# Sliding-window attention and gating, then a routed mixture-of-experts, with layer norms

A Trainium2 kernel in Tile, and a series of changes to it. Each change is traced through the code, then its result is given.

`phase_a` and `phase_b` compute projections, attention over two key blocks, gating, the first norm and the router; `rank` then sorts the experts by load into slots whose capacities are in `CAP`. `moe` walks a list `pieces` of weight halves in one software-pipelined loop: `load` fetches a piece on `nc.sync` `LD` trips ahead, `hi` on ScalarE and `lo` on VectorE split it into two fp16 parts `LA` trips ahead, and `multiply` runs its matmuls. `glu1` to `glu5` and `down` drain PSUM one trip later, and `combine` adds the weighted rows to `acc` by an indirect DMA. `run` builds under `tc.manual_schedule()`, so each engine's stream follows the code, while the semaphores and the slot waits are added automatically. `rescue` recomputes in fp32 what the fp16 range or the capacities did not cover, and `final` applies the second norm.

## The inputs

The reference program's inputs, by name, type and shape:

~~~text
x: float32 [1, 1024, 1024]
w_in: float32 [1, 1024, 1792]
b_in: float32 [1, 1792]
sinks: float32 [1, 8]
ln_v_g: float32 [1, 512]
ln_v_b: float32 [1, 512]
w_spatial: float32 [1, 8, 128, 128]
b_spatial: float32 [1, 8, 128]
w_out: float32 [1, 1024, 1024]
b_out: float32 [1, 1024]
ln1_g: float32 [1, 1024]
ln1_b: float32 [1, 1024]
w_router: float32 [1, 1024, 32]
b_router: float32 [1, 32]
w_gate: float32 [1, 32, 1024, 1024]
b_gate: float32 [1, 32, 1024]
w_up: float32 [1, 32, 1024, 1024]
b_up: float32 [1, 32, 1024]
w_down: float32 [1, 32, 1024, 1024]
b_down: float32 [1, 32, 1024]
ln2_g: float32 [1, 1024]
ln2_b: float32 [1, 1024]
~~~

## The kernel

This version passes the check below. Parts that the changes do not touch are left out, as marked.

~~~python
import math
from contextlib import ExitStack
import concourse.bass as bass
import concourse.tile as tile
from concourse import mybir
from concourse._compat import with_exitstack
F32 = mybir.dt.float32
F32R = mybir.dt.float32r
F16 = mybir.dt.float16
I32 = mybir.dt.int32
AF = mybir.ActivationFunctionType
OP = mybir.AluOpType
AX = mybir.AxisListType
PSUM = bass.MemoryType.PSUM
DRAM = bass.MemoryType.DRAM
S, D, NB = 1024, 1024, 8
ALPHA = 2.0 ** 0.25
EPS = 1e-5
NEG = -1e30
SENT = -3.0e38
BIG = 3.0e38
NE = 32
LIMIT = 7.0
HS, WS, ZS = 2.0 ** 4, 2.0 ** 10, 2.0 ** 8
G2S = 2.0 ** 11
CAP = [256, 244, 216, 204, 192, 186, 180, 172, 164, 160, 154, 150, 148, 144, 140, 136,
       132, 130, 126, 124, 120, 118, 114, 110, 106, 104, 102, 98, 96, 92, 88, 80]
ORDER = [r for i in range(NE // 2) for r in (i, NE - 1 - i)]
CAP = [CAP[r] for r in ORDER]
NFL = NE * 12
class Layer:
    def __init__(self, tc, ctx, a):
        self.tc, self.nc, self.a = tc, tc.nc, a
        self.base = ctx.enter_context(tc.tile_pool(name="base", bufs=1))
        self.dram = ctx.enter_context(tc.tile_pool(name="dram", bufs=1, space=DRAM))
    def consts(self):
        nc, p, a = self.nc, self.base, self.a
        self.iden = p.tile([128, 128], F32, name="iden")
        ones = p.tile([128, 128], F32, name="ones")
        nc.gpsimd.memset(ones, 1.0)
        nc.gpsimd.affine_select(self.iden, ones, pattern=[[-1, 128]], compare_op=OP.is_equal, fill=0.0,
                                base=0, channel_multiplier=1)
        self.amask = p.tile([128, 2, 128], F32, name="amask")
# ... lines 44 to 48 left out
        self.i4 = p.tile([128, 32], F32, name="i4")
# ... lines 50 to 52 left out
        self.mhalf = p.tile([128, 8], F32, name="mhalf")
        nc.gpsimd.memset(self.mhalf, -0.5)
        self.iden16 = p.tile([128, 128], F16, name="iden16")
        nc.gpsimd.tensor_copy(self.iden16, self.iden)
        self.ones16 = p.tile([128, 128], F16, name="ones16")
        nc.gpsimd.memset(self.ones16, 1.0)
        self.below = p.tile([128, 128], F16, name="below")
        nc.gpsimd.affine_select(self.below, self.ones16, pattern=[[1, 128]], compare_op=OP.is_gt, fill=0.0,
                                base=0, channel_multiplier=-1)
        self.iota1 = p.tile([128, 256], F16, name="iota1")
        nc.gpsimd.iota(self.iota1, pattern=[[1, 256]], base=1, channel_multiplier=0,
                       allow_small_or_imprecise_dtypes=True)
        self.dummy = p.tile([128, 2], F32, name="dummy")
# ... lines 66 to 68 left out
        self.tri = p.tile([96, 32], F32, name="tri")
        self.ibd = p.tile([96, 96], F32, name="ibd")
# ... lines 71 to 75 left out
        self.ecol = p.tile([32, 1], F16, name="ecol")
        nc.gpsimd.iota(self.ecol, pattern=[[1, 1]], base=0, channel_multiplier=1,
                       allow_small_or_imprecise_dtypes=True)
        self.LG = p.tile([128, NB, 36], F32, name="LG")
        nc.gpsimd.memset(self.LG, SENT)
        self.T8 = p.tile([128, NB, 8], F32, name="T8")
        nc.gpsimd.memset(self.T8, SENT)
        self.M = p.tile([128, NB, NE], F16, name="M")
        self.cum = p.tile([128, NB + 1, NE], F16, name="cum")
        nc.gpsimd.memset(self.cum[:, 0], 0.0)
        self.TS = p.tile([96, NB, 128], F16, name="TS")
        self.FH = p.tile([128, NB], F32, name="FH")
        self.htab = self.dram.tile([S + 128, 2 * D], F16, name="htab")
        self.h32 = self.dram.tile([S + 128, D], F32, name="h32")
        self.acc = self.dram.tile([S + 128, D], F32, name="acc")
    def load_consts_a(self):
        nc, p, a = self.nc, self.keep, self.a
        self.bT = p.tile([128, 9], F32, name="bT")
        nc.gpsimd.dma_start(self.bT, a["b_t"])
        self.sink = p.tile([128, 8], F32, name="sink")
        nc.gpsimd.dma_start(self.sink, a["sink"].to_broadcast([128, 8]))
    def row(self, pool, name, n, eng=None):
        t = pool.tile([128, n], F32, name=name)
        (eng or self.nc.gpsimd).dma_start(t, self.a[name].to_broadcast([128, n]))
        return t
    def phase_a(self):
# ... lines 102 to 105 left out
        self.q = p.tile([128, 4, S], F32, name="q")
        self.kbd = p.tile([128, 2, S], F32, name="kbd")
        self.v = p.tile([128, NB, 128], F32, name="v")
        self.u = p.tile([128, 4, S], F32, name="u")
        self.g = p.tile([128, NB, 512], F32, name="g")
        nc.gpsimd.memset(self.kbd[0:64, 1], 0.0)
        nc.gpsimd.memset(self.kbd[64:128, 0], 0.0)
        zero = pa.tile([128, S], F32, name="zero")
        nc.gpsimd.memset(zero, 0.0)
        nc.gpsimd.dma_start(self.htab[S:], zero.bitcast(F16))
        nc.gpsimd.dma_start(self.h32[S:], zero)
        nc.gpsimd.dma_start(self.acc[S:], zero)
        xh, xl = {}, {}
        def load_x(h):
            xr = pa.tile([128, 8, 512], F32, name="raw", bufs=1)
            for k in range(0, 8, 2):
                nc.sync.dma_start(xr[:, k:k + 2], a["x_t"][h, :, k:k + 2])
            return xr
        def split_x(h, xr, k):
            t = pa.tile([128, 512], F32R, name="xh", bufs=10)
            nc.scalar.activation(t, xr[:, k], AF.Copy)
            xh[h, k] = t
            l = pa.tile([128, 512], F32R, name="xl", bufs=10)
            nc.vector.tensor_sub(l, xr[:, k], t.bitcast(F32))
            xl[h, k] = l
        def load_w(pc):
            kind, c0, n = pc
            if kind == "T":
                w = pa.tile([128, 8, 128 * n], F32, name="rw", bufs=2)
                for i in range(n):
                    nc.sync.dma_start(w[:, :, 128 * i:128 * i + 128], a["w_t"][c0 + i])
            else:
                w = pa.tile([128, 8, 320], F32, name="rw", bufs=2)
                nc.sync.dma_start(w, a["w_m"][c0])
            return w
        def split_w(pc, w):
            n = w.shape[2]
            wh = pa.tile([128, 8, n], F32R, name="wh", bufs=2)
            wl = pa.tile([128, 8, n], F32R, name="wl", bufs=2)
            for k in range(0, 8, 4):
                nc.scalar.activation(wh[:, k:k + 4], w[:, k:k + 4], AF.Copy)
                nc.vector.tensor_sub(wl[:, k:k + 4], w[:, k:k + 4], wh[:, k:k + 4].bitcast(F32))
            return wh, wl
        PIECES = [("T", 0, 2), ("T", 2, 2), ("T", 4, 1), ("M", 0, 0), ("M", 1, 0), ("T", 5, 2), ("T", 7, 2)]
        seq = [(h, pc) for h in range(2) for pc in PIECES]
        self.bvg = self.row(pa, "b_vg", 640)
        self.lvg = self.row(pa, "ln_vg", 512)
        self.lvb = self.row(pa, "ln_vb", 512)
        raw = {0: load_w(PIECES[0])}
        xr = {0: load_x(0)}
        raw[1] = load_w(PIECES[1])
        W = {0: split_w(PIECES[0], raw[0])}
        for k in range(8):
            split_x(0, xr[0], k)
        def t_chunk(h, pc, i, wh, wl):
            c = pc[1] + i
            pt = ps.tile([128, 512], F32, name="pt", bufs=4)
            cs = slice(128 * i, 128 * i + 128)
# ... lines 164 to 176 left out
        def m_block(h, pc, t, wh, wl):
            b = 4 * h + t
            pm = ps.tile([128, 512], F32, name="pt", bufs=4)
            ts = slice(128 * t, 128 * t + 128)
            for k in range(8):
                nc.tensor.matmul(pm[:, :320], xh[h, k][:, ts], wh[:, k], start=(k == 0), stop=False)
                nc.tensor.matmul(pm[:, :320], xl[h, k][:, ts], wh[:, k], start=False, stop=False)
                nc.tensor.matmul(pm[:, :320], xh[h, k][:, ts], wl[:, k], start=False, stop=(k == 7))
            if pc[1] == 0:
                nc.vector.tensor_add(self.v[:, b], pm[:, :128], self.bvg[:, :128])
                nc.vector.tensor_add(self.g[:, b, :192], pm[:, 128:320], self.bvg[:, 128:320])
            else:
                nc.vector.tensor_add(self.g[:, b, 192:], pm[:, :320], self.bvg[:, 320:])
                nc.scalar.activation(self.g[:, b], self.g[:, b], AF.Gelu_apprx_tanh)
                self.ln_v(b)
        for i, (h, pc) in enumerate(seq):
            if i + 1 < len(seq):
                if i + 1 == len(PIECES):
                    split_x(1, xr[1], 0)
                    split_x(1, xr[1], 1)
                W[i + 1] = split_w(seq[i + 1][1], raw.pop(i + 1))
            if i + 2 < len(seq):
                raw[i + 2] = load_w(seq[i + 2][1])
            if i == 1:
                xr[1] = load_x(1)
            wh, wl = W.pop(i)
            if pc[0] == "T":
                for j in range(pc[2]):
                    t_chunk(h, pc, j, wh, wl)
            else:
                for t in range(4):
                    m_block(h, pc, t, wh, wl)
            if i + 1 == len(PIECES):
                for k in range(2, 8):
                    split_x(1, xr[1], k)
    def ln_v(self, b):
        nc, pa = self.nc, self.pa
        g = self.g[:, b].rearrange("p (a d) -> p a d", d=64)
        st = pa.tile([128, 4, 8], F32, name="lnst", bufs=2)
        sq = pa.tile([128, 8, 64], F32, name="lnsq", bufs=2)
        def bc(x):
            return x[:, :, None].to_broadcast([128, 8, 64])
# ... lines 219 to 228 left out
    def phase_b(self):
        tc, nc, a = self.tc, self.nc, self.a
        pb, ps = self.pb, self.psb
        woh = pb.tile([128, 8, D], F32R, name="woh")
        wol = pb.tile([128, 8, D], F32R, name="wol")
        wsT = pb.tile([128, 8, 128], F32, name="wsT")
# ... lines 235 to 238 left out
        bs = pb.tile([128, 4, 128], F32, name="bs")
# ... lines 240 to 244 left out
        wr = pb.tile([128, 8, 32], F32, name="wr")
        nc.gpsimd.dma_start(wr, a["w_r"])
        def wo_piece(n):
            w = pb.tile([128, 8, 128], F32, name="t4k", bufs=3)
            nc.sync.dma_start(w, a["w_o"][n])
            return w
        def wo_split(n, w):
            cs = slice(128 * n, 128 * n + 128)
            nc.scalar.activation(woh[:, :, cs], w, AF.Copy)
            nc.vector.tensor_sub(wol[:, :, cs], w, woh[:, :, cs].bitcast(F32))
        P, ST, MX, XB, H = {}, {}, {}, {}, {}
        def load_xb(b):
            x = pb.tile([128, D], F32, name="xb", bufs=2)
            nc.sync.dma_start(x, a["x"][b])
            nc.scalar.mul(x, x, ALPHA)
            nc.gpsimd.tensor_add(x, x, bout)
            XB[b] = x
        PT, PO, PG, MH, HT, PL, TK = {}, {}, {}, {}, {}, {}, {}
        def scores(b):
# ... lines 264 to 267 left out
            s = P[b] = pb.tile([128, 4, 2, 256], F32, name="s", bufs=1)
            st = ST[b] = pb.tile([128, 5, 8], F32, name="st", bufs=2)
            for c in range(4):
                pp = ps.tile([128, 2, 256], F32, name="psc", bufs=2)
# ... lines 272 to 284 left out
        def weigh(b):
            nk = 256 if b else 128
            s, st = P[b], ST.pop(b)
            nc.vector.tensor_add(st[:, 4], st[:, 3], st[:, 2])
            nc.vector.reciprocal(st[:, 4], st[:, 4])
            for i in range(8):
                nc.vector.tensor_scalar(s[:, i // 2, i % 2, :nk], s[:, i // 2, i % 2, :nk], st[:, 4, i:i + 1], None,
                                        op0=OP.mult)
        def blocks(b):
            return [(0, b - 1), (1, b)] if b else [(0, b)]
        def turn(b):
            s = P.pop(b)
            for i, kb in blocks(b):
                for z in range(2):
                    pp = ps.tile([128, 4, 128], F32, name="pst", bufs=2)
                    for c in range(4):
                        nc.tensor.transpose(pp[:, c], s[:, c, z, 128 * i:128 * i + 128], self.iden)
                    t = PT[b, i, z] = pb.tile([128, 4, 128], F32, name="pT", bufs=4)
                    nc.scalar.copy(t, pp)
        def attend(b):
            mh, ml = MX[b]
            po = ps.tile([128, 4, 128], F32, name="pso", bufs=2)
            n = len(blocks(b))
            for i, kb in blocks(b):
                for z in range(2):
                    nc.tensor.matmul(po[64 * z:64 * z + 64], self.v[:, kb, 64 * z:64 * z + 64], PT.pop((b, i, z)),
                                     start=(i == 0), stop=(i == n - 1))
            nc.scalar.copy(mh[:, 0:4], po)
            nc.vector.tensor_sub(ml[:, 0:4], po, mh[:, 0:4].bitcast(F32))
        def gate(b):
            mh = pb.tile([128, 8, 128], F32R, name="mh", bufs=2)
            ml = pb.tile([128, 8, 128], F32R, name="ml", bufs=2)
            MX[b] = mh, ml
            pg = ps.tile([128, 4, 128], F32, name="pso", bufs=2)
# ... lines 319 to 323 left out
            sg = pb.tile([128, 4, 128], F32, name="sg", bufs=1)
# ... lines 325 to 328 left out
        def out_mm(b, n):
            mh, ml = MX[b]
            cs = slice(512 * n, 512 * n + 512)
            po = PO[b, n] = ps.tile([128, 512], F32, name="psp", bufs=2)
            for k in range(8):
                nc.tensor.matmul(po, mh[:, k], woh[:, k, cs], start=(k == 0), stop=False)
                nc.tensor.matmul(po, ml[:, k], woh[:, k, cs], start=False, stop=False)
                nc.tensor.matmul(po, mh[:, k], wol[:, k, cs], start=False, stop=(k == 7))
        def out_add(b, n):
            x = XB[b]
            cs = slice(512 * n, 512 * n + 512)
            nc.vector.tensor_add(x[:, cs], PO.pop((b, n)), x[:, cs])
            if n == 0:
                HT[b] = pb.tile([128, 2, 6], F32, name="bn", bufs=2), pb.tile([128, 4], F32, name="mv", bufs=2)
            nc.vector.bn_stats(HT[b][0][:, n], x[:, cs])
            if n:
                self.scale1(*HT[b])
        def norm1(b):
            x = XB[b]
            st, mv = HT.pop(b)
            self.scale2(mv)
            nc.scalar.activation(x, x, AF.Identity, scale=mv[:, 2:3], bias=mv[:, 3:4])
            nc.gpsimd.tensor_mul(x, x, l1g)
        def norm2(b):
            h = XB[b]
            nc.vector.tensor_add(h, h, l1b)
            hi = pb.tile([128, 2, D], F16, name="t4k", bufs=3)
# ... lines 356 to 361 left out
            ha = pb.tile([128, D], F32, name="t4k", bufs=3)
            nc.gpsimd.tensor_scalar(ha, h, ALPHA, None, op0=OP.mult)
            nc.sync.dma_start(self.acc[rows], ha)
        def route1(b):
            h = XB.pop(b)
            hT = H[b] = pb.tile([128, 8, 128], F32, name="t4k", bufs=3)
            for n in range(2):
                pp = ps.tile([128, 4, 128], F32, name="pst", bufs=2)
                for c in range(4):
                    k = 4 * n + c
                    nc.tensor.transpose(pp[:, c], h[:, 128 * k:128 * k + 128], self.iden)
                nc.scalar.copy(hT[:, 4 * n:4 * n + 4], pp)
        def route2(b):
            hT = H.pop(b)
            pl = ps.tile([128, 512], F32, name="psc", bufs=2)
            for k in range(8):
                gs = slice(32 * (k % 4), 32 * (k % 4) + 32)
                nc.tensor.matmul(pl[gs, :128], wr[:, k], hT[:, k], start=(k < 4), stop=(k >= 4),
                                 tile_position=(0, 32 * (k % 4)))
            lp = PL[b] = pb.tile([128, 128], F32, name="lp", bufs=1)
            nc.vector.tensor_copy(lp, pl[:, :128])
        def route3(b):
            p2 = ps.tile([128, 512], F32, name="psc", bufs=2)
# ... lines 385 to 387 left out
            t8 = pb.tile([128, 8], F32, name="t8", bufs=2)
            nc.vector.max(t8, lg)
            gt = pb.tile([128, 44], F32, name="gt", bufs=1)
# ... lines 391 to 394 left out
            mr = pb.tile([128, 36], F32, name="mr", bufs=2)
# ... lines 396 to 400 left out
        def route4(b):
            gt, mk = TK.pop(b), self.M[:, b]
            p3 = ps.tile([128, 512], F32, name="psc", bufs=2)
            nc.tensor.matmul(p3[:, :32], self.below, mk, start=True, stop=False)
            nc.tensor.matmul(p3[:, :32], self.ones16, self.cum[:, b], start=False, stop=True)
            nc.vector.reciprocal(gt[:, 34:35], gt[:, 33:34])
            nc.vector.scalar_tensor_tensor(gt[:, 0:32], gt[:, 0:32], gt[:, 34:35], mk, op0=OP.mult, op1=OP.mult)
            sk = TK[b] = pb.tile([128, 96], F16, name="sk", bufs=2)
            nc.vector.tensor_copy(sk[:, 32:64], gt[:, 0:32])
            nc.vector.tensor_sub(gt[:, 0:32], gt[:, 0:32], sk[:, 32:64])
            nc.vector.tensor_scalar(sk[:, 64:96], gt[:, 0:32], G2S, None, op0=OP.mult)
            nc.vector.scalar_tensor_tensor(sk[:, 0:32], p3[:, :32], 1.0, mk, op0=OP.add, op1=OP.mult)
        def route5(b):
            p4 = ps.tile([128, 1024], F16, name="psc", bufs=2)
            nc.tensor.transpose(p4[:96, :128], TK.pop(b), self.iden16)
            nc.vector.tensor_copy(self.TS[:, b], p4[:96, :128])
# ... lines 417 to 419 left out
        for n in range(8):
            wo_split(n, w[n])
            if n + 2 < 8:
                w.append(wo_piece(n + 2))
        weigh(0)
        gate(0)
# ... lines 426 to 429 left out
            def do(f, blk, *x):
                if 0 <= blk < NB:
                    f(blk, *x)
# ... lines 433 to 450 left out
    def rank(self):
        nc, p, ps = self.nc, self.pm, self.psr
        self.V = p.tile([128, NB, NE, 4], F16, name="V")
# ... lines 454 to 456 left out
        self.PP = p.tile([128, NB, NE], F16, name="PP")
        w = p.tile([96, 8], F32, name="rkw")
        row = p.tile([128, NE], F32, name="crow")
        tot = p.tile([128, 3, NE], F16, name="tot")
        nc.vector.tensor_copy(tot, self.cum[:, NB:NB + 1].to_broadcast([128, 3, NE]))
        pr = ps.tile([128, 512], F32, name="pr", bufs=2)
# ... lines 463 to 466 left out
        eq = p.tile([96, NE], F32, name="eq")
        nc.vector.scalar_tensor_tensor(eq, row[:96], w[:, 0:1], self.tri, op0=OP.is_equal, op1=OP.mult)
        nc.vector.scalar_tensor_tensor(eq, row[:96], w[:, 0:1], eq, op0=OP.is_gt, op1=OP.add,
                                       accum_out=w[:, 1:2])
        perm = p.tile([96, 96], F16, name="perm")
        nc.vector.tensor_scalar(perm, self.ibd, w[:, 1:2], None, op0=OP.is_equal)
        cnt = p.tile([32, 1], F16, name="cnt")
        nc.vector.tensor_copy(cnt, w[:32, 0:1])
        pe = ps.tile([128, 512], F32, name="pr", bufs=2)
        nc.tensor.matmul(pe[0:1, 0:32], self.ecol, perm[0:32, 0:32], start=True, stop=True)
        nc.tensor.matmul(pe[0:1, 32:64], cnt, perm[0:32, 0:32], start=True, stop=True)
        self.slot_e = p.tile([1, NE], I32, name="slot_e")
        nc.vector.tensor_copy(self.slot_e, pe[0:1, 0:32])
        self.slot_c = p.tile([1, NE], F32, name="slot_c")
        nc.vector.tensor_copy(self.slot_c, pe[0:1, 32:64])
        for g in range(2):
            pv = ps.tile([128, 4, 128], F32, name="pv", bufs=2)
            for i in range(4):
                nc.tensor.matmul(pv[:, i, :96], self.TS[:, 4 * g + i], perm, start=True, stop=True)
            nc.vector.tensor_copy(self.PP[:, 4 * g:4 * g + 4], pv[:, :, 0:32])
            for i in range(2):
                nc.vector.tensor_copy(self.V[:, 4 * g:4 * g + 4, :, 2 + i], pv[:, :, 32 + 32 * i:64 + 32 * i])
    def moe(self):
        tc, nc, a, pm, ps = self.tc, self.nc, self.a, self.pw, self.psm
        E, BI, IDX, GW, XG, XT, HID, YT = {}, {}, {}, {}, {}, {}, {}, {}
        def subs(j):
            n = CAP[j]
            return [(0, min(n, 128))] + ([(128, n - 128)] if n > 128 else [])
        def onehot(j):
            n = CAP[j]
            oh = OH[j] = pm.tile([128, NB, n], F16, name="oh", bufs=1)
            nc.vector.tensor_tensor(oh, self.iota1[:, None, :n].to_broadcast([128, NB, n]),
                                    self.PP[:, :, j:j + 1].to_broadcast([128, NB, n]), op=OP.is_equal)
        def rows_of(j):
            oh = OH.pop(j)
            pt = ps.tile([128, 512], F32, name="pt", bufs=2)
            for i, (o, m) in enumerate(subs(j)):
                p4 = PT[j, o] = pt[:, 4 * i:4 * i + 4]
                for b in range(NB):
                    nc.tensor.matmul(p4[:m], oh[:, b, o:o + m], self.V[:, b, j], start=(b == 0), stop=(b == NB - 1))
        def index(j):
            for o, m in subs(j):
                t = pm.tile([128, 4], F32, name="ixf", bufs=4)
                nc.vector.tensor_copy(t[:m], PT.pop((j, o))[:m])
                ix = IDX[j, o] = pm.tile([128, 1], I32, name="ix", bufs=10)
                nc.vector.scalar_tensor_tensor(t[:m, 0:1], t[:m, 1:2], self.dummy[:m, 1:2], t[:m, 0:1],
                                               op0=OP.mult, op1=OP.add)
                nc.vector.tensor_scalar(ix[:m], t[:m, 0:1], self.dummy[:m, 0:1], None, op0=OP.add)
                gw = GW[j, o] = pm.tile([128, 1], F32, name="gw", bufs=10)
                nc.vector.scalar_tensor_tensor(gw[:m], t[:m, 3:4], 1.0 / G2S, t[:m, 2:3], op0=OP.mult, op1=OP.add)
        def gather(j):
            for o, m in subs(j):
                x = XG[j, o] = pm.tile([128, 2 * D], F16, name="xg", bufs=4)
                nc.gpsimd.indirect_dma_start(out=x[:m], out_offset=None, in_=self.htab,
                                             in_offset=bass.IndirectOffsetOnAxis(ap=IDX[j, o][:m], axis=0))
        XP = {}
        def xpose(j, o, m):
            if o == 0:
                XT[j] = pm.tile([128, 2, 8, CAP[j]], F16, name="xt", bufs=2)
            x = XG.pop((j, o))
            for z in range(2):
                pt = XP[j, o, z] = ps.tile([128, 8, 128], F16, name="pt", bufs=2)
                for k in range(8):
                    nc.tensor.transpose(pt[:, k, :m], x[:m, z * D + 128 * k:z * D + 128 * k + 128],
                                        self.iden16[:m, :m])
        def xcopy(j, o, m):
            for z in range(2):
                nc.scalar.copy(XT[j][:, z, :, o:o + m], XP.pop((j, o, z))[:, :, :m])
        pieces, at = [], {}
        for s in range(NE + 1):
            if s == NE:
                pieces += [(None, 0, 0)] * 2
            for hf in range(2):
                for kind, j in (("g", s), ("u", s), ("d", s - 1)):
                    if 0 <= j < NE:
                        at[kind, j, hf] = len(pieces)
                        pieces.append((kind, j, hf))
        RAW, W, OH, PT, PG = {}, {}, {}, {}, {}
        nfl = [0]
        self.FL = self.pm.tile([128, NFL], F32, name="FL")
        def load(i):
            if not 0 <= i < len(pieces):
                return
            kind, j, hf = pieces[i]
            if kind is None:
                return
            if j not in E:
                E[j] = nc.sync.value_load(self.slot_e[0:1, j:j + 1], min_val=0, max_val=NE - 1)
                BI[j] = pm.tile([128, 24], F32, name="bi", bufs=3)
                nc.sync.dma_start(BI[j], a["b_e"][bass.ds(E[j], 1)].rearrange("o p c -> p (o c)"))
            src = a["w_" + kind][bass.ds(E[j], 1), hf].rearrange("o p k c -> p (o k) c")
            for z in range(2):
                w = RAW[i, z] = pm.tile([128, 4, 512], F32, name="raw", bufs=6)
                nc.sync.dma_start(w, src[:, 4 * z:4 * z + 4])
        def hi(i, z):
            if z == 0:
                W[i] = pm.tile([128, 2, 8, 512], F16, name="wsp", bufs=4)
            nc.scalar.activation(W[i][:, 0, 4 * z:4 * z + 4], RAW[i, z], AF.Copy, scale=WS)
        def lo(i, z):
            t = W[i][:, :, 4 * z:4 * z + 4]
            nc.vector.scalar_tensor_tensor(t[:, 1], RAW.pop((i, z)), WS, t[:, 0], op0=OP.mult, op1=OP.subtract,
                                           accum_out=self.FL[:, nfl[0]:nfl[0] + 1])
            nfl[0] += 1
        def mm(out, w, x, fc):
            n = 0
            for k in range(8):
                for wz, xz in ((0, 0), (0, 1), (1, 0)):
                    nc.tensor.matmul(out, w[:, wz, k, 128 * fc:128 * fc + 128], x[:, xz, k], start=(n == 0), stop=(n == 23))
                    n += 1
        def bc(t, c0, nf, n):
            return t[:, c0:c0 + nf, None].to_broadcast([128, nf, n])
        def groups(j):
            nf = 4 if CAP[j] <= 128 else 2
            return [(f, nf) for f in range(0, 4, nf)]
        def multiply(i):
            kind, j, hf = pieces[i]
            n = CAP[j]
            w = W.pop(i)
            x = (HID if kind == "d" else XT)[j]
            for f, nf in groups(j):
                pt = ps.tile([128, 512], F32, name="p" + kind, bufs=2)
                pt = PG[kind, j, hf, f] = pt[:, :nf * n].rearrange("p (f n) -> p f n", n=n)
                for q in range(nf):
                    mm(pt[:, q], w, x, f + q)
        GV, UV = {}, {}
        def glu1(j, hf, f, nf):
            n = CAP[j]
            c = 4 * hf + f
            if c == 0:
                HID[j] = pm.tile([128, 2, 8, n], F16, name="hid", bufs=2)
            pg, pu = PG.pop(("g", j, hf, f)), PG.pop(("u", j, hf, f))
            def tmp(nm):
                return pm.tile([128, 512], F32, name=nm, bufs=2)[:, :nf * n].rearrange("p (f n) -> p f n", n=n)
            gv, uv = GV[j, c], UV[j, c] = tmp("gv"), tmp("uv")
            nc.vector.scalar_tensor_tensor(gv, pg, 1.0 / (HS * WS), bc(BI[j], c, nf, n), op0=OP.mult, op1=OP.add)
            nc.vector.tensor_scalar(gv, gv, LIMIT, None, op0=OP.min)
            nc.vector.scalar_tensor_tensor(uv, pu, 1.0 / (HS * WS), bc(BI[j], 8 + c, nf, n), op0=OP.mult, op1=OP.add)
            nc.vector.tensor_scalar(uv, uv, LIMIT, -LIMIT, op0=OP.min, op1=OP.max)
        def glu2(j, c):
            nc.scalar.activation(GV[j, c], GV[j, c], AF.Gelu_apprx_sigmoid)
        def glu3(j, c):
            nc.vector.scalar_tensor_tensor(UV[j, c], UV[j, c], 1.0, GV[j, c], op0=OP.add, op1=OP.mult)
        def glu4(j, c, nf):
            nc.scalar.activation(HID[j][:, 0, c:c + nf], UV[j, c], AF.Copy, scale=ZS)
        def glu5(j, c, nf):
            h = HID[j][:, :, c:c + nf]
            nc.vector.scalar_tensor_tensor(h[:, 1], UV[j, c], ZS, h[:, 0], op0=OP.mult, op1=OP.subtract)
        def down(j, hf, f, nf):
            n = CAP[j]
            c = 4 * hf + f
            if c == 0:
                YT[j] = pm.tile([128, 8, n], F32, name="yt", bufs=1)
            nc.vector.scalar_tensor_tensor(YT[j][:, c:c + nf], PG.pop(("d", j, hf, f)), 1.0 / (ZS * WS),
                                           bc(BI[j], 16 + c, nf, n), op0=OP.mult, op1=OP.add)
        YP = {}
        def turn(j, o, m):
            for g in range(2):
                pt = YP[j, o, g] = ps.tile([128, 4, 128], F32, name="pt", bufs=2)
                for i in range(4):
                    nc.tensor.transpose(pt[:m, i], YT[j][:, 4 * g + i, o:o + m], self.iden)
        def combine(j, o, m):
            y = pm.tile([128, D], F32, name="y", bufs=2)
            for g in range(2):
                nc.scalar.activation(y[:m, 512 * g:512 * g + 512], YP.pop((j, o, g))[:m].rearrange("p a b -> p (a b)"),
                                     AF.Copy, scale=GW[j, o][:m])
            nc.gpsimd.indirect_dma_start(out=self.acc, out_offset=bass.IndirectOffsetOnAxis(ap=IDX[j, o][:m], axis=0),
                                         in_=y[:m], in_offset=None, compute_op=OP.add)
        LA, LD = 2, 4
        n = len(pieces)
        ev = {}
        for j in range(NE):
            t = at["g", j, 0]
            for k, (f, d) in enumerate(((onehot, 11), (rows_of, 10), (index, 9), (gather, 8))):
                ev.setdefault((max(t - d, -6 + k), f.__name__), []).append((f, (j,)))
            for q, (o, m) in enumerate(subs(j)):
                for f in (xpose, xcopy):
                    ev.setdefault((max(t - 3 + q, -2 + q), f.__name__), []).append((f, (j, o, m)))
                for f in (turn, combine):
                    ev.setdefault((at["d", j, 1] + 2 + q, f.__name__), []).append((f, (j, o, m)))
        def run(i, *names):
            for nm in names:
                for f, x in ev.pop((i, nm), []):
                    f(*x)
        for i in range(LD):
            load(i)
        for i in range(-6, n + 4):
            run(i, "index", "turn", "xpose")
            kind, j, hf = pieces[i - 1] if 0 < i <= n else (None, 0, 0)
            gr = groups(j)
            sp = [(i + LA, z) for z in range(2)] if 0 <= i + LA < n and pieces[i + LA][0] else []
            if kind == "u":
                for f, nf in gr:
                    glu1(j, hf, f, nf)
            if kind == "d":
                for f, nf in gr:
                    down(j, hf, f, nf)
            for x in sp:
                hi(*x)
            if kind == "u":
                for f, nf in gr:
                    glu2(j, 4 * hf + f)
            for x in sp[:1]:
                lo(*x)
            if kind == "u":
                for f, nf in gr:
                    glu3(j, 4 * hf + f)
                    glu4(j, 4 * hf + f, nf)
            for x in sp[1:]:
                lo(*x)
            if kind == "u":
                for f, nf in gr:
                    glu5(j, 4 * hf + f, nf)
            run(i, "combine", "xcopy", "onehot", "gather")
            if 0 <= i < n and pieces[i][0]:
                multiply(i)
            run(i, "rows_of")
            if i >= 0:
                load(i + LD)
        assert not ev
    def rescue(self):
        tc, nc, a, pm = self.tc, self.nc, self.a, self.pm
        with tc.tile_pool(name="psq", bufs=1, space=PSUM) as ps:
            bad = pm.tile([128, NFL + NB], F32, name="bad")
            nc.vector.tensor_scalar(bad[:, :NFL], self.FL, 0.0, 0.0, op0=OP.mult, op1=OP.not_equal)
            nc.vector.tensor_scalar(bad[:, NFL:], self.FH, 0.0, 0.0, op0=OP.mult, op1=OP.not_equal)
            bs = pm.tile([128, 1], F32, name="bads")
            nc.vector.tensor_reduce(bs, bad, axis=AX.X, op=OP.max)
            on = pm.tile([128, 128], F32, name="onesf")
            nc.vector.memset(on, 1.0)
            pt = ps.tile([128, 512], F32, name="pa", bufs=1)
            nc.tensor.matmul(pt[:, 0:1], on, bs, start=True, stop=True)
            ok = pm.tile([128, 1], F32, name="okf")
            nc.vector.tensor_scalar(ok, pt[:, 0:1], 0.5, None, op0=OP.is_lt)
            first = pm.tile([128, NE], F32, name="first")
            for j in range(NE):
                nc.vector.memset(first[:, j:j + 1], float(CAP[j]))
            nc.vector.tensor_scalar(first, first, ok, None, op0=OP.mult)
            rest = pm.tile([1, NE], F32, name="rest")
            nc.vector.tensor_sub(rest, self.slot_c, first[0:1])
            flag = pm.tile([1, 4], I32, name="flag")
            most = pm.tile([1, 2], F32, name="most")
# ... lines 708 to 710 left out
            nblk = pm.tile([1, NE], I32, name="nblk")
            nb = pm.tile([1, NE], F32, name="nblkf")
            step = pm.tile([1, NE], F32, name="step")
# ... lines 714 to 720 left out
        with tc.If(some > 0):
            with tc.tile_pool(name="rq", bufs=1) as p, tc.tile_pool(name="psq2", bufs=1, space=PSUM) as ps:
                with tc.If(allr > 0):
                    for b in range(NB):
                        x = p.tile([128, D], F32, name="x", bufs=2)
# ... lines 726 to 728 left out
                with tc.For_i(0, NE, 1) as j:
                    vj = p.tile([128, NB, 4], F16, name="vj")
                    nc.vector.tensor_copy(vj, self.V[:, :, bass.ds(j, 1)].rearrange("p b o c -> p b (o c)"))
                    pj = p.tile([128, NB], F32, name="pj")
                    nc.vector.tensor_copy(pj, self.PP[:, :, bass.ds(j, 1)].rearrange("p b o -> p (b o)"))
                    at = p.tile([128, 1], F32, name="at")
                    nc.vector.tensor_copy(at, first[:, bass.ds(j, 1)])
                    e = nc.sync.value_load(self.slot_e[0:1, bass.ds(j, 1)], min_val=0, max_val=NE - 1)
                    bi = p.tile([128, 24], F32, name="bi")
                    nc.sync.dma_start(bi, a["b_e"][bass.ds(e, 1)].rearrange("o p c -> p (o c)"))
                    nk = nc.values_load(nblk[0:1, bass.ds(j, 1)], min_val=0, max_val=NB)
                    with tc.For_i(0, nk, 1):
                        self.block(p, ps, vj, pj, at, e, bi)
    def block(self, p, ps, vj, pj, at, e, bi):
        nc, a = self.nc, self.a
        io = p.tile([128, 128], F32, name="io")
        nc.vector.tensor_scalar(io, self.iota1[:, :128], at, None, op0=OP.add)
        nc.vector.tensor_scalar(at, at, 128.0, None, op0=OP.add)
        oh = p.tile([128, NB, 128], F16, name="oh")
        for b in range(NB):
            nc.vector.tensor_scalar(oh[:, b], io, pj[:, b:b + 1], None, op0=OP.is_equal)
        pt = ps.tile([128, 512], F32, name="pa", bufs=1)
        for b in range(NB):
            nc.tensor.matmul(pt[:, :4], oh[:, b], vj[:, b], start=(b == 0), stop=(b == NB - 1))
        t = p.tile([128, 4], F32, name="t")
        nc.vector.tensor_copy(t, pt[:, :4])
        ix = p.tile([128, 1], I32, name="ix")
        nc.vector.scalar_tensor_tensor(t[:, 0:1], t[:, 1:2], self.dummy[:, 1:2], t[:, 0:1], op0=OP.mult, op1=OP.add)
        nc.vector.tensor_scalar(ix, t[:, 0:1], self.dummy[:, 0:1], None, op0=OP.add)
        gw = p.tile([128, 1], F32, name="gw")
        nc.vector.scalar_tensor_tensor(gw, t[:, 3:4], 1.0 / G2S, t[:, 2:3], op0=OP.mult, op1=OP.add)
        x = p.tile([128, D], F32, name="xr")
        nc.gpsimd.indirect_dma_start(out=x, out_offset=None, in_=self.h32,
                                     in_offset=bass.IndirectOffsetOnAxis(ap=ix, axis=0))
        def turn(src, name):
            dst = p.tile([128, NB, 128], F32, name=name)
            for g in range(2):
                pp = ps.tile([128, 4, 128], F32, name="pb", bufs=2)
                for i in range(4):
                    nc.tensor.transpose(pp[:, i], src(4 * g + i), self.iden)
                nc.vector.tensor_copy(dst[:, 4 * g:4 * g + 4], pp)
            return dst
        def product(kind, hf, rhs, name):
            w = p.tile([128, 8, 512], F32, name="w", bufs=2)
            nc.sync.dma_start(w, a["w_" + kind][bass.ds(e, 1), hf].rearrange("o p k c -> p (o k) c"))
            pp = ps.tile([128, 4, 128], F32, name=name, bufs=1)
            for f in range(4):
                for k in range(8):
                    nc.tensor.matmul(pp[:, f], w[:, k, 128 * f:128 * f + 128], rhs[:, k], start=(k == 0), stop=(k == 7))
            return pp
        def bc(c):
            return bi[:, c:c + 4, None].to_broadcast([128, 4, 128])
        xT = turn(lambda i: x[:, 128 * i:128 * i + 128], "xT")
        hid = p.tile([128, 8, 128], F32, name="hd")
        for hf in range(2):
            pg = product("g", hf, xT, "pg")
            pu = product("u", hf, xT, "pu")
            gv = p.tile([128, 4, 128], F32, name="gv")
            uv = p.tile([128, 4, 128], F32, name="uv")
# ... lines 788 to 791 left out
            nc.vector.tensor_scalar(uv, uv, LIMIT, -LIMIT, op0=OP.min, op1=OP.max)
            nc.vector.scalar_tensor_tensor(hid[:, 4 * hf:4 * hf + 4], uv, 1.0, gv, op0=OP.add, op1=OP.mult)
        yt = p.tile([128, 8, 128], F32, name="yt")
        for hf in range(2):
            py = product("d", hf, hid, "pg")
            nc.vector.tensor_add(yt[:, 4 * hf:4 * hf + 4], py, bc(16 + 4 * hf))
        y = turn(lambda i: yt[:, i], "yr")
        nc.vector.tensor_scalar(y, y, gw, None, op0=OP.mult)
        nc.gpsimd.indirect_dma_start(out=self.acc, out_offset=bass.IndirectOffsetOnAxis(ap=ix, axis=0),
                                     in_=y.rearrange("p a b -> p (a b)"), in_offset=None, compute_op=OP.add)
    def final(self):
        nc, a, p = self.nc, self.a, self.pf
        l2g = self.row(p, "ln2_g", D)
        l2b = self.row(p, "ln2_b", D)
        for b in range(NB):
            x = p.tile([128, D], F32, name="x", bufs=4)
            nc.sync.dma_start(x, self.acc[128 * b:128 * b + 128])
            self.norm(p, x, l2g, l2b)
            nc.scalar.dma_start(a["out"][128 * b:128 * b + 128], x)
    def scale1(self, st, mv):
        nc = self.nc
        nc.vector.bn_aggr(mv[:, 0:2], st)
        nc.vector.tensor_scalar(mv[:, 1:2], mv[:, 1:2], EPS, None, op0=OP.add)
        nc.gpsimd.tensor_tensor(mv[:, 2:3], mv[:, 1:2], self.mhalf[:, 0:1], op=OP.pow)
    def scale2(self, mv):
        self.nc.vector.tensor_scalar(mv[:, 3:4], mv[:, 0:1], mv[:, 2:3], -1.0, op0=OP.mult, op1=OP.mult)
    def norm(self, p, x, g, b):
        nc = self.nc
        st = p.tile([128, 2, 6], F32, name="bn", bufs=2)
        for n in range(2):
            nc.vector.bn_stats(st[:, n], x[:, 512 * n:512 * n + 512])
        mv = p.tile([128, 4], F32, name="mv", bufs=2)
        self.scale1(st, mv)
        self.scale2(mv)
        nc.scalar.activation(x, x, AF.Identity, scale=mv[:, 2:3], bias=mv[:, 3:4])
        nc.gpsimd.tensor_mul(x, x, g)
        nc.vector.tensor_add(x, x, b)
    def run(self):
        tc = self.tc
        with tc.manual_schedule():
            self.consts()
            with tc.tile_pool(name="keep", bufs=1) as self.keep:
                self.load_consts_a()
                with tc.tile_pool(name="pa", bufs=1) as self.pa, tc.tile_pool(name="psa", bufs=1, space=PSUM) as self.psa:
                    self.phase_a()
                with tc.tile_pool(name="pb", bufs=1) as self.pb, tc.tile_pool(name="psb", bufs=1, space=PSUM) as self.psb:
                    self.phase_b()
            with tc.tile_pool(name="pm", bufs=1) as self.pm:
                with tc.tile_pool(name="psr", bufs=1, space=PSUM) as self.psr:
                    self.rank()
                with tc.tile_pool(name="pw", bufs=1) as self.pw, tc.tile_pool(name="psm", bufs=1, space=PSUM) as self.psm:
                    self.moe()
                self.rescue()
            with tc.tile_pool(name="pf", bufs=1) as self.pf:
                self.final()
@with_exitstack
def hybrid_layer(ctx, tc, a):
    Layer(tc, ctx, a).run()
def lay(x, w_in, b_in, sinks, ln_v_g, ln_v_b, w_spatial, b_spatial, w_out, b_out, ln1_g, ln1_b, w_router, b_router, w_gate, b_gate,
# ... lines 851 to 878 left out
    for g in range(3):
        slots[g, :, g] = ORDER
    d["slots"] = slots.reshape(96, 96)
    d["ln2_g"], d["ln2_b"] = c(ln2_g), c(ln2_b)
    return d
def kernel(**inputs):
    import numpy as np
    import concourse.bacc as bacc
    from concourse.bass_utils import run_bass_kernel_spmd
    arrays = lay(**{k: np.asarray(v) for k, v in inputs.items()})
    nc = bacc.Bacc("TRN2", target_bir_lowering=False, num_devices=1)
    aps = {n: nc.dram_tensor(n, x.shape, mybir.dt.from_np(x.dtype), kind="ExternalInput").ap() for n, x in arrays.items()}
    aps["out"] = nc.dram_tensor("out", (S, D), F32, kind="ExternalOutput").ap()
    with tile.TileContext(nc) as tc:
        hybrid_layer(tc, aps)
    r = run_bass_kernel_spmd(nc, [arrays], core_ids=[0])
    return r.results[0]["out"].reshape(1, S, D)
~~~

## The check

Each version is built for the chip and then run in the instruction-level simulator with its race detector on. The run must end, and the outputs must be finite and agree with the reference within bounds. A version can fail by a data race (a PSUM bank conflict among them), a semaphore race, a deadlock, NaN or inf, wrong values, a read of memory that it has not written, or a refusal by the build. The simulator fills memory that was never written with NaN and refuses most reads of bytes that still belong to an earlier tile. Tile gives a tile its slot at its first write; tiles of one tag take their slots in the order in which the code first writes them, while other ready work may be reordered; a deadlock over slots is found when the kernel is built.

## Change 1, to the kernel above

~~~diff
--- before.py
+++ after.py
@@ -25,6 +25,7 @@
 G2S = 2.0 ** 11
 CAP = [256, 244, 216, 204, 192, 186, 180, 172, 164, 160, 154, 150, 148, 144, 140, 136,
        132, 130, 126, 124, 120, 118, 114, 110, 106, 104, 102, 98, 96, 92, 88, 80]
+XB, WB, RB, GB, LALD = 2, 3, 6, 4, (2, 4)
 ORDER = [r for i in range(NE // 2) for r in (i, NE - 1 - i)]
 CAP = [CAP[r] for r in ORDER]
 NFL = NE * 12
@@ -508,7 +509,7 @@
             for o, m in subs(j):
                 t = pm.tile([128, 4], F32, name="ixf", bufs=4)
                 nc.vector.tensor_copy(t[:m], PT.pop((j, o))[:m])
-                ix = IDX[j, o] = pm.tile([128, 1], I32, name="ix", bufs=10)
+                ix = IDX[j, o] = pm.tile([128, 1], I32, name="ix", bufs=16)
                 nc.vector.scalar_tensor_tensor(t[:m, 0:1], t[:m, 1:2], self.dummy[:m, 1:2], t[:m, 0:1],
                                                op0=OP.mult, op1=OP.add)
                 nc.vector.tensor_scalar(ix[:m], t[:m, 0:1], self.dummy[:m, 0:1], None, op0=OP.add)
@@ -516,7 +517,7 @@
                 nc.vector.scalar_tensor_tensor(gw[:m], t[:m, 3:4], 1.0 / G2S, t[:m, 2:3], op0=OP.mult, op1=OP.add)
         def gather(j):
             for o, m in subs(j):
-                x = XG[j, o] = pm.tile([128, 2 * D], F16, name="xg", bufs=4)
+                x = XG[j, o] = pm.tile([128, 2 * D], F16, name="xg", bufs=GB)
                 nc.gpsimd.indirect_dma_start(out=x[:m], out_offset=None, in_=self.htab,
                                              in_offset=bass.IndirectOffsetOnAxis(ap=IDX[j, o][:m], axis=0))
         XP = {}
@@ -552,7 +553,7 @@
                 return
             if j not in E:
                 E[j] = nc.sync.value_load(self.slot_e[0:1, j:j + 1], min_val=0, max_val=NE - 1)
-                BI[j] = pm.tile([128, 24], F32, name="bi", bufs=3)
+                BI[j] = pm.tile([128, 24], F32, name="bi", bufs=6)
                 nc.sync.dma_start(BI[j], a["b_e"][bass.ds(E[j], 1)].rearrange("o p c -> p (o c)"))
             src = a["w_" + kind][bass.ds(E[j], 1), hf].rearrange("o p k c -> p (o k) c")
             for z in range(2):
@@ -560,7 +561,7 @@
                 nc.sync.dma_start(w, src[:, 4 * z:4 * z + 4])
         def hi(i, z):
             if z == 0:
-                W[i] = pm.tile([128, 2, 8, 512], F16, name="wsp", bufs=4)
+                W[i] = pm.tile([128, 2, 8, 512], F16, name="wsp", bufs=WB)
             nc.scalar.activation(W[i][:, 0, 4 * z:4 * z + 4], RAW[i, z], AF.Copy, scale=WS)
         def lo(i, z):
             t = W[i][:, :, 4 * z:4 * z + 4]
@@ -593,7 +594,7 @@
             n = CAP[j]
             c = 4 * hf + f
             if c == 0:
-                HID[j] = pm.tile([128, 2, 8, n], F16, name="hid", bufs=2)
+                HID[j] = pm.tile([128, 2, 8, n], F16, name=f"hid{j % 2}", bufs=2)
             pg, pu = PG.pop(("g", j, hf, f)), PG.pop(("u", j, hf, f))
             def tmp(nm):
                 return pm.tile([128, 512], F32, name=nm, bufs=2)[:, :nf * n].rearrange("p (f n) -> p f n", n=n)
@@ -631,7 +632,7 @@
                                      AF.Copy, scale=GW[j, o][:m])
             nc.gpsimd.indirect_dma_start(out=self.acc, out_offset=bass.IndirectOffsetOnAxis(ap=IDX[j, o][:m], axis=0),
                                          in_=y[:m], in_offset=None, compute_op=OP.add)
-        LA, LD = 2, 4
+        LA, LD = LALD
         n = len(pieces)
         ev = {}
         for j in range(NE):
~~~

The change puts several buffer counts and the lookahead pair into constants, cuts `wsp` from four slots to three, raises `ix` and `bi`, and splits `hid` into one tag per expert parity. Two things are to be checked: whether three `wsp` slots hold every split piece alive between `hi` and `multiply`, and whether the pools still fit in SBUF with two `hid` tags of two slots each.

`hi` writes a new `wsp` tile for piece i+2 in trip i, since `LALD` gives `LA` = 2. The last reader of a piece is `multiply(i)`, which pops `W[i]` in trip i. When `hi` starts on piece i+2, pieces i and i+1 still await their matmuls, and `multiply(i - 1)` stands in the trip before. Two tiles are waiting and one is being written, so `WB` = 3 slots hold them, and the matmuls that free the third precede the write in the code.

A `wsp` slot is 2 x 8 x 512 fp16 values, 16,384 bytes per partition, and one of them is given back. The slots of a tag have the size of its largest tile. `hid0` serves capacities up to 256, two slots of 8,192 bytes, which is what the single tag took. `hid1` serves ranks 31 down to 16, capacities up to 132: two slots of 4,224 bytes, 8,448 more. Six `ix` slots padded to 32 bytes and three `bi` slots of 96 bytes add 480. `pw` ends 7,456 bytes smaller than in the kernel above.

Verdict: it passes the check.

Result: the version passed the check.

## Change 2, on top of change 1

~~~diff
--- before.py
+++ after.py
@@ -513,7 +513,7 @@
                 nc.vector.scalar_tensor_tensor(t[:m, 0:1], t[:m, 1:2], self.dummy[:m, 1:2], t[:m, 0:1],
                                                op0=OP.mult, op1=OP.add)
                 nc.vector.tensor_scalar(ix[:m], t[:m, 0:1], self.dummy[:m, 0:1], None, op0=OP.add)
-                gw = GW[j, o] = pm.tile([128, 1], F32, name="gw", bufs=10)
+                gw = GW[j, o] = pm.tile([128, 1], F32, name="gw", bufs=16)
                 nc.vector.scalar_tensor_tensor(gw[:m], t[:m, 3:4], 1.0 / G2S, t[:m, 2:3], op0=OP.mult, op1=OP.add)
         def gather(j):
             for o, m in subs(j):
@@ -523,7 +523,7 @@
         XP = {}
         def xpose(j, o, m):
             if o == 0:
-                XT[j] = pm.tile([128, 2, 8, CAP[j]], F16, name="xt", bufs=2)
+                XT[j] = pm.tile([128, 2, 8, CAP[j]], F16, name=f"xt{j % 2}", bufs=XB)
             x = XG.pop((j, o))
             for z in range(2):
                 pt = XP[j, o, z] = ps.tile([128, 8, 128], F16, name="pt", bufs=2)
@@ -534,14 +534,17 @@
             for z in range(2):
                 nc.scalar.copy(XT[j][:, z, :, o:o + m], XP.pop((j, o, z))[:, :, :m])
         pieces, at = [], {}
-        for s in range(NE + 1):
+        for s in range(0, NE + 2, 2):
             if s == NE:
-                pieces += [(None, 0, 0)] * 2
-            for hf in range(2):
-                for kind, j in (("g", s), ("u", s), ("d", s - 1)):
-                    if 0 <= j < NE:
-                        at[kind, j, hf] = len(pieces)
-                        pieces.append((kind, j, hf))
+                pieces.append((None, 0, 0))
+            prev = [("d", s - 2, 0), ("d", s - 2, 1), ("d", s - 1, 0), ("d", s - 1, 1)]
+            for t, (j, hf) in enumerate(((s, 0), (s + 1, 0), (s, 1), (s + 1, 1))):
+                if s == NE and t == 2:
+                    pieces.append((None, 0, 0))
+                for pc in (("g", j, hf), ("u", j, hf), prev[t]):
+                    if 0 <= pc[1] < NE:
+                        at[pc] = len(pieces)
+                        pieces.append(pc)
         RAW, W, OH, PT, PG = {}, {}, {}, {}, {}
         nfl = [0]
         self.FL = self.pm.tile([128, NFL], F32, name="FL")
@@ -553,11 +556,11 @@
                 return
             if j not in E:
                 E[j] = nc.sync.value_load(self.slot_e[0:1, j:j + 1], min_val=0, max_val=NE - 1)
-                BI[j] = pm.tile([128, 24], F32, name="bi", bufs=6)
+                BI[j] = pm.tile([128, 24], F32, name="bi", bufs=3)
                 nc.sync.dma_start(BI[j], a["b_e"][bass.ds(E[j], 1)].rearrange("o p c -> p (o c)"))
             src = a["w_" + kind][bass.ds(E[j], 1), hf].rearrange("o p k c -> p (o k) c")
             for z in range(2):
-                w = RAW[i, z] = pm.tile([128, 4, 512], F32, name="raw", bufs=6)
+                w = RAW[i, z] = pm.tile([128, 4, 512], F32, name="raw", bufs=RB)
                 nc.sync.dma_start(w, src[:, 4 * z:4 * z + 4])
         def hi(i, z):
             if z == 0:
~~~

The change interleaves the pieces of two experts, gives `xt` a tag per parity, raises `gw` to 16 slots, sets `bi` to three, and sizes `raw` by `RB`. Two things are to be checked: whether each `xt` tag frees a slot before `xcopy` fills the next expert of that parity, and whether three `bi` slots cover every expert whose biases `glu1` or `down` still reads when `load` fetches another.

`xcopy` fills `XT[0]` from trip -2, and its last reader is piece 5, `("u", 0, 1)`. `XT[2]` is filled from trip 5 into the second of the `XB` = 2 slots of `xt0`, and `XT[4]` from trip 17. `XT[1]` is last read by piece 7, and `XT[3]` is filled from trip 8. Each `xt` tag has a free slot in time.

`load` writes `BI[j]` with the first piece of expert j. Experts 0 to 3 start at pieces 0, 2, 8 and 11, so `load(11)` in trip 7 writes a fourth `bi` tile while `BI[0]`, `BI[1]` and `BI[2]` hold all three slots. The last reader of `BI[0]` is `down` in trip 14, which needs `multiply(13)` for `("d", 0, 1)`.

Piece 13 is fetched by `load(13)` in trip 9, on `nc.sync`, behind the DMA into `BI[3]`. The Trainium skill, "DMA: Bandwidth & Descriptors", puts the wait on the issuing sequencer ahead of dispatch. The `raw` tiles of pieces 11 to 13 are therefore never fetched, `multiply(13)` never runs, and `BI[0]` never leaves its slot.

Verdict: it deadlocks.

Result: the version deadlocked.

~~~text
DeadlockException: Deadlock detected!
Tile bi_4368 (needed by I-4369, InstDMACopy from kernel.py::560) is waiting for a slot of tag 'bi' (without tag= or offset=, a tile's tag is its name) of pool 'pw' (bufs=3); all of that tag's slots are held by bi_3180, bi_3199, bi_3977.
If the tiles on a line above must be live at the same time, raise bufs= for their tag or give some of them another tag.
  line 896, in kernel: with tile.TileContext(nc) as tc:
~~~

## Change 3, on top of change 1

~~~diff
--- before.py
+++ after.py
@@ -513,7 +513,7 @@
                 nc.vector.scalar_tensor_tensor(t[:m, 0:1], t[:m, 1:2], self.dummy[:m, 1:2], t[:m, 0:1],
                                                op0=OP.mult, op1=OP.add)
                 nc.vector.tensor_scalar(ix[:m], t[:m, 0:1], self.dummy[:m, 0:1], None, op0=OP.add)
-                gw = GW[j, o] = pm.tile([128, 1], F32, name="gw", bufs=10)
+                gw = GW[j, o] = pm.tile([128, 1], F32, name="gw", bufs=16)
                 nc.vector.scalar_tensor_tensor(gw[:m], t[:m, 3:4], 1.0 / G2S, t[:m, 2:3], op0=OP.mult, op1=OP.add)
         def gather(j):
             for o, m in subs(j):
@@ -523,7 +523,7 @@
         XP = {}
         def xpose(j, o, m):
             if o == 0:
-                XT[j] = pm.tile([128, 2, 8, CAP[j]], F16, name="xt", bufs=2)
+                XT[j] = pm.tile([128, 2, 8, CAP[j]], F16, name=f"xt{j % 2}", bufs=XB)
             x = XG.pop((j, o))
             for z in range(2):
                 pt = XP[j, o, z] = ps.tile([128, 8, 128], F16, name="pt", bufs=2)
@@ -534,14 +534,17 @@
             for z in range(2):
                 nc.scalar.copy(XT[j][:, z, :, o:o + m], XP.pop((j, o, z))[:, :, :m])
         pieces, at = [], {}
-        for s in range(NE + 1):
+        for s in range(0, NE + 2, 2):
             if s == NE:
-                pieces += [(None, 0, 0)] * 2
-            for hf in range(2):
-                for kind, j in (("g", s), ("u", s), ("d", s - 1)):
-                    if 0 <= j < NE:
-                        at[kind, j, hf] = len(pieces)
-                        pieces.append((kind, j, hf))
+                pieces.append((None, 0, 0))
+            prev = [("d", s - 2, 0), ("d", s - 2, 1), ("d", s - 1, 0), ("d", s - 1, 1)]
+            for t, (j, hf) in enumerate(((s, 0), (s + 1, 0), (s, 1), (s + 1, 1))):
+                if s == NE and t == 2:
+                    pieces.append((None, 0, 0))
+                for pc in (("g", j, hf), ("u", j, hf), prev[t]):
+                    if 0 <= pc[1] < NE:
+                        at[pc] = len(pieces)
+                        pieces.append(pc)
         RAW, W, OH, PT, PG = {}, {}, {}, {}, {}
         nfl = [0]
         self.FL = self.pm.tile([128, NFL], F32, name="FL")
~~~

The change interleaves the pieces of two experts in `pieces`, gives `xt` a tag per parity with `XB` slots, and raises `gw` to 16 slots. Two things are to be checked: whether the `bi`, `ix` and `gw` slots cover all experts alive at once in the new order, and whether every `d` piece comes after the last `glu5` of its expert and before its `turn`.

For m from 1 to 15, experts 2m and 2m+1 start at pieces 12m-4 and 12m-1. Up to m = 14, `load` writes `BI[2m+3]` in trip 12m+7; `down` reads `BI[2m-1]` until trip 12m+8 and `BI[2m-2]` until 12m+2. Five experts are alive and `bi` has six slots. From m = 2 on, `index(2m+1)` runs in trip 12m-10, while the combines of expert 2m-4 start in trip 12m-9 and those of 2m-5 are over. Six experts are alive. The largest count is at experts 26 to 31, which have 2, 1, 2, 2, 2 and 2 entries in `subs`: eleven tiles against 16 slots of `ix` and of `gw`.

Experts 2m and 2m+1 end their `u` pieces at 12m+3 and 12m+6, so `glu5` is done in trips 12m+4 and 12m+7. Their first `d` pieces are 12m+10 and 12m+16, and for the last pair 189 and 192 against trips 184 and 187. `down` runs one trip after a `d` piece, and `turn` starts two trips after the second. The single `yt` slot holds too: in trip 193 the last `turn` of expert 30 stands ahead of the first `down` of 31.

Verdict: it passes the check.

Result: the version passed the check.

## Change 4, on top of change 3

~~~diff
--- before.py
+++ after.py
@@ -560,7 +560,7 @@
                 nc.sync.dma_start(BI[j], a["b_e"][bass.ds(E[j], 1)].rearrange("o p c -> p (o c)"))
             src = a["w_" + kind][bass.ds(E[j], 1), hf].rearrange("o p k c -> p (o k) c")
             for z in range(2):
-                w = RAW[i, z] = pm.tile([128, 4, 512], F32, name="raw", bufs=6)
+                w = RAW[i, z] = pm.tile([128, 4, 512], F32, name="raw", bufs=RB)
                 nc.sync.dma_start(w, src[:, 4 * z:4 * z + 4])
         def hi(i, z):
             if z == 0:
@@ -597,7 +597,7 @@
             n = CAP[j]
             c = 4 * hf + f
             if c == 0:
-                HID[j] = pm.tile([128, 2, 8, n], F16, name=f"hid{j % 2}", bufs=2)
+                HID[j] = pm.tile([128, 2, 8, n], F16, name="hid", bufs=2)
             pg, pu = PG.pop(("g", j, hf, f)), PG.pop(("u", j, hf, f))
             def tmp(nm):
                 return pm.tile([128, 512], F32, name=nm, bufs=2)[:, :nf * n].rearrange("p (f n) -> p f n", n=n)
@@ -635,7 +635,7 @@
                                      AF.Copy, scale=GW[j, o][:m])
             nc.gpsimd.indirect_dma_start(out=self.acc, out_offset=bass.IndirectOffsetOnAxis(ap=IDX[j, o][:m], axis=0),
                                          in_=y[:m], in_offset=None, compute_op=OP.add)
-        LA, LD = LALD
+        LA, LD = 2, 4
         n = len(pieces)
         ev = {}
         for j in range(NE):
~~~

The change sizes `raw` by `RB`, gives all experts one `hid` tag with two slots, and writes `LA, LD` as literals again. Two things are to be checked: whether `RB` slots of `raw` hold the pieces that `load` fetches ahead of `hi` and `lo`, and whether two `hid` slots suffice when `glu4` first writes an expert while earlier experts still await their `d` pieces.

`RB` is 6 and the literals 2 and 4 equal `LALD`. When `load(i + LD)` stands at the end of trip i, `lo` has read piece i+2, so pieces i+3 and i+4 need four `raw` tiles. Six slots hold them as long as the loop advances.

`HID[j]` gets its slot when `glu4` first writes it, one trip after `("u", j, 0)`. For experts 0, 1 and 2 those are pieces 1, 3 and 9, so the writes fall in trips 2, 4 and 10. `HID[0]` is read by pieces 10 and 13, `HID[1]` by 16 and 19. In trip 10 both `hid` slots are held, and `glu4` of expert 2 waits on ScalarE for `multiply(13)`.

`multiply(13)` needs `W[13]`, which `hi` writes on ScalarE in trip 11, behind that `glu4`. The Trainium skill, "PSUM — Partial Sum Buffer", calls ScalarE's queue strict FIFO. So `glu4` waits for `multiply(13)`, this for `hi` of piece 13, and this for `glu4`. The `raw` tiles of pieces 13 to 15 then stay unread in all six slots, and `load(16)` stalls as a consequence.

Verdict: it deadlocks.

Result: the version deadlocked.

~~~text
DeadlockException: Deadlock detected!
Tile hid_4621 (needed by I-4641, InstActivation from kernel.py::614) is waiting for a slot of tag 'hid' (without tag= or offset=, a tile's tag is its name) of pool 'pw' (bufs=2); all of that tag's slots are held by hid_3617, hid_3854.
Tile raw_5001 (needed by I-5002, InstDMACopy from kernel.py::564) is waiting for a slot of tag 'raw' (without tag= or offset=, a tile's tag is its name) of pool 'pw' (bufs=6); all of that tag's slots are held by raw_4617, raw_4619, raw_4762, raw_4764, raw_4885, raw_4887.
If the tiles on a line above must be live at the same time, raise bufs= for their tag or give some of them another tag.
  line 896, in kernel: with tile.TileContext(nc) as tc:
~~~

## Change 5, to the kernel above

~~~diff
--- before.py
+++ after.py
@@ -25,7 +25,9 @@
 G2S = 2.0 ** 11
 CAP = [256, 244, 216, 204, 192, 186, 180, 172, 164, 160, 154, 150, 148, 144, 140, 136,
        132, 130, 126, 124, 120, 118, 114, 110, 106, 104, 102, 98, 96, 92, 88, 80]
-ORDER = [r for i in range(NE // 2) for r in (i, NE - 1 - i)]
+XB, WB, RB, GB, LALD = 1, 3, 6, 4, (2, 4)
+PAIRS = [8, 7, 9, 6, 10, 5, 11, 4, 12, 3, 13, 2, 14, 1, 15, 0]
+ORDER = [r for i in PAIRS for r in (i, NE - 1 - i)]
 CAP = [CAP[r] for r in ORDER]
 NFL = NE * 12
 class Layer:
@@ -479,6 +481,11 @@
         nc.vector.tensor_copy(self.slot_e, pe[0:1, 0:32])
         self.slot_c = p.tile([1, NE], F32, name="slot_c")
         nc.vector.tensor_copy(self.slot_c, pe[0:1, 32:64])
+        self.over = p.tile([1, NE + 1], F32, name="over")
+        self.first = p.tile([1, NE], F32, name="first")
+        for j in range(NE):
+            nc.gpsimd.memset(self.first[:, j:j + 1], float(CAP[j]))
+        nc.gpsimd.tensor_sub(self.over[:, 0:NE], self.slot_c, self.first)
         for g in range(2):
             pv = ps.tile([128, 4, 128], F32, name="pv", bufs=2)
             for i in range(4):
~~~

The change reorders the expert slots through `PAIRS`, adds constants, and makes `rank` compute `self.over` from `self.slot_c` and a new `self.first`. Two things are to be checked: whether the new `ORDER` names each rank once and keeps `CAP`, `slots` and the `moe` schedule consistent, and whether the `first` tile of `rank` is released before `rescue` writes its own `first` in the same pool.

`PAIRS` lists 0 to 15 once each, and `NE - 1 - i` adds 31 to 16, so `ORDER` names all 32 ranks once. `CAP` and `slots[g, :, g] = ORDER` take the same list, so a position's capacity and rank agree. `pieces` does not depend on `ORDER`. For j from 4 on, `index(j)` runs in trip 6j-11 and the combines of expert j-4 end by 6j-12, so four experts hold `ix` and `gw` tiles. Even positions have two each; odd ones have two only at 25 and 29, ranks 17 and 16. That gives at most seven tiles against ten slots.

`self.first` and the `first` of `rescue` share a tag in `pm`, whose `bufs=1` gives one slot. In `rank`, 32 `nc.gpsimd.memset` calls write the tile and `nc.gpsimd.tensor_sub(self.over[:, 0:NE], self.slot_c, self.first)` reads it. The attribute is new in this diff, so no unchanged line reads it. The subtraction needs only those memsets and `slot_c`, which `rank` copies out of PSUM above it. It completes without anything from `rescue`, whose `nc.vector.memset(first[:, j:j + 1], float(CAP[j]))` then takes the released slot.

Verdict: it passes the check.

Result: the version passed the check.
